# A change to a kernel

A Trainium2 kernel in raw Bass. Each change is traced through the code before it is run; then its result is given, and at the end why.

## The inputs

From the reference program:

~~~python
D_MODEL = 1024
BATCH = 1
SEQ = 1024
DEPTH = 1
DEC_BATCH = 8
DEC_SEQ = 4
PAST_LEN = 8192
PAGE_SIZE = 128
SSM_D_INNER = 1536
SSM_HEAD_DIM = 64
SSM_HEADS = SSM_D_INNER // SSM_HEAD_DIM
SSM_GROUPS = 4
SSM_HEADS_PER_GROUP = SSM_HEADS // SSM_GROUPS
SSM_STATE = 128
SSM_CONV = 4
SSM_CHUNK = 128
SSM_CONV_DIM = SSM_D_INNER + 2 * SSM_GROUPS * SSM_STATE
GM_WIDTH = 512
GM_GROUPS = 4
GM_GROUP_DIM = GM_WIDTH // GM_GROUPS
GM_CHUNK = 128
IN_DIM = SSM_D_INNER + SSM_CONV_DIM + SSM_HEADS + 2 * GM_WIDTH
MEM_LEN = 256
MEM_HEADS = 4
MEM_HEAD_DIM = D_MODEL // MEM_HEADS
MOE_GROUPS = 4
MOE_EXPERTS_PER_GROUP = 4
MOE_EXPERTS = MOE_GROUPS * MOE_EXPERTS_PER_GROUP
MOE_TOP_K = 2
MOE_D_FF = 512
MOE_BLOCK = 128
NORM_EPS = 1e-6
kernel_name = 'hybrid_ssd_gmlp_hmoe_decode_step'
~~~

The reference program's inputs, by name, type and shape:

~~~text
x_prompt: float32 [1, 1024, 1024]
x_sample: float32 [8, 4, 1024]
mem_prompt: float32 [1, 256, 1024]
state_ssm: float32 [1, 8, 24, 64, 128]
state_conv: float32 [1, 8, 3, 2560]
cache_mem_k: float32 [1, 8, 256, 4, 256]
cache_mem_v: float32 [1, 8, 256, 4, 256]
norm_mix: float32 [1, 1024]
w_in: float32 [1, 1024, 5144]
conv_w: float32 [1, 4, 2560]
conv_b: float32 [1, 2560]
dt_bias: float32 [1, 24]
a_log: float32 [1, 24]
d_skip: float32 [1, 24]
ssm_norm: float32 [1, 1536]
w_a_proj: float32 [1, 1536, 1024]
gm_ln_g: float32 [1, 512]
gm_ln_b: float32 [1, 512]
gm_ws: float32 [1, 4, 128, 128]
gm_bs: float32 [1, 4, 128]
w_b_proj: float32 [1, 512, 1024]
w_gate: float32 [1, 1024, 2048]
b_gate: float32 [1, 2048]
w_out: float32 [1, 1024, 1024]
norm_mem: float32 [1, 1024]
norm_memkv: float32 [1, 1024]
w_mem_q: float32 [1, 1024, 1024]
w_mem_k: float32 [1, 1024, 1024]
w_mem_v: float32 [1, 1024, 1024]
w_mem_o: float32 [1, 1024, 1024]
norm_ffn: float32 [1, 1024]
w_router_group: float32 [1, 1024, 4]
b_router_group: float32 [1, 4]
w_router_expert: float32 [1, 1024, 16]
b_router_expert: float32 [1, 4, 4]
w_expert_gate: float32 [1, 16, 1024, 512]
w_expert_up: float32 [1, 16, 1024, 512]
w_expert_down: float32 [1, 16, 512, 1024]
norm_final: float32 [1024]
~~~

## The kernel

This version passes the check below. Parts that the changes do not touch are left out, as marked.

~~~python
from contextlib import ExitStack
import numpy as np
import concourse.bass as bass
import concourse.mybir as mybir
from concourse.alu_op_type import AluOpType as ALU
ACT = mybir.ActivationFunctionType
AX = mybir.AxisListType.X
F32 = mybir.dt.float32
I32 = mybir.dt.int32
U32 = mybir.dt.uint32
F32R = mybir.dt.float32r
P = 128
BANK = 512
D = 1024
SEQ = 1024
NB, LS = 8, 4
NS = NB * LS
T = SEQ + NS
NC = SEQ // P
NT = NC + 1
TP = NT * P
DK = D // P
# ... lines 23 to 28 left out
XF = DI // P
GM = 512
GMF = GM // P
ML, MH, MD = 256, 4, 256
MT = ML // P
# ... lines 34 to 48 left out
    def __init__(self, eng, sem, base=0):
        self.eng, self.sem, self.base, self.n = eng, sem, base, 0
# ... lines 51 to 58 left out
class Prog:
    def __init__(self, nc, d, out, stages):
        self.nc, self.d, self.out, self.stages = nc, d, out, stages
        self.ctx = ExitStack()
        self.names, self.sems, self.n_out = [], [], 0
    def sb(self, name, shape, dt=F32, ctx=None):
        if name in self.names:
            name = f"{name}_{len(self.names)}"
        self.names.append(name)
        return (ctx or self.ctx).enter_context(self.nc.sbuf_tensor(name, list(shape), dt))
    def sb_at(self, name, shape, dt=F32, ctx=None):
        t = self.sb(name, shape, dt, ctx)
        return t, self.nc.sbuf_base - int(np.prod(shape[1:])) * 4
    def alias(self, name, shape, at):
        return self.nc.alloc_sbuf_tensor_at(name, list(shape), F32R, offset=at)
# ... lines 74 to 80 left out
    def sem(self, name):
        s = self.nc.alloc_semaphore(name)
        self.sems.append(s)
        return s
    def keep_busy(self, bank, n):
        for _ in range(n):
            self.nc.tensor.matmul(self.psum[:, bank, 0:P], self.ident[:], self.ident[:], start=True, stop=True)
# ... lines 88 to 92 left out
MERGED_AT = 197952
OUT_PARTS_AT = 120032
OUT_LAST_AT = 181472
# ... lines 96 to 101 stand in the diff
def stage_constants(g, first):
    nc, d = g.nc, g.d
    ps = g.psum
# ... lines 105 to 134 left out
def stage_norm(g, tag, x, gain, dst, tiles, x_dram=None):
    nc, ps = g.nc, g.psum
# ... lines 137 to 139 left out
    with ExitStack() as ctx:
# ... lines 141 to 150 left out
        s_tr = g.sem(tag + "_turned")
# ... lines 152 to 170 left out
        def _(act):
# ... lines 172 to 179 left out
            for t in range(tiles):
                q = t % ring
                if t >= ring:
                    act.wait_ge(s_tr, t - ring + 1)
                nc.scalar.activation(xn[:, q, :], x[:, t, :], ACT.Copy, scale=rstd[:, t:t + 1]).then_inc(s_xn, 1)
        @block.tensor
        def _(pe):
            for t in range(tiles):
# ... lines 188 to 194 left out
                tr.then_inc(s_tr, 1)
        @block.vector
        def _(dve):
            for t in range(tiles):
                q = t % ring
                dve.wait_ge(s_tr, t + 1)
# ... lines 201 to 204 left out
    nc.tensor.matmul(out, ah, w_h, start=start, stop=False)
    nc.tensor.matmul(out, ah, w_l, start=False, stop=False)
# ... lines 207 to 219 left out
        self.w, w_at = g.sb_at("r_w", [P, 2, DK, BANK], ctx=ctx)
        self.turned = TurnedIn(g, w_at)
# ... lines 222 to 258 left out
def stage_rows(g, first):
    nc, ps = g.nc, g.psum
# ... lines 261 to 264 left out
    TA, TB = 6, 3
    HS = 32
    with ExitStack() as ctx:
        g.sb("r_w_offset", [P, 40], ctx=ctx)
        wh = g.sb("r_w_high", [P, DK, BANK], F32R, ctx=ctx)
        wl = g.sb("r_w_low", [P, DK, BANK], F32R, ctx=ctx)
# ... lines 271 to 284 left out
        ah, al = g.acs_parts
        s_at, s_ahr, s_alr, s_ast = (g.sem("r_acs_" + n) for n in ("turned", "high", "low", "stored"))
        s_sq, s_ms, s_xr, s_xn, s_tr, s_xz = (g.sem("r_x_" + n) for n in (
# ... lines 288 to 291 left out
        s_mm = g.sem("r_product")
        s_ev = g.sem("r_evacuated")
# ... lines 294 to 305 left out
        s_wh, s_wl, s_wf = g.sem("r_w_high_ready"), g.sem("r_w_low_ready"), g.sem("r_w_parts_used")
# ... lines 307 to 309 left out
        PW, VB = 4, 5
# ... lines 311 to 318 left out
        def turned(c):
# ... lines 320 to 356 left out
        def _(pe):
# ... lines 358 to 385 left out
            def product(j, c):
# ... lines 387 to 449 left out
        def _(act):
# ... lines 451 to 474 left out
            def w_high(j):
                if j:
                    act.wait_ge(s_w[j % 2], 16 * ((j + 1) // 2))
                for p in range(PW):
                    if j and p < PW - 1:
                        act.wait_ge(s_wf, (j - 1) * (PW - 1) + p + 1)
                    elif j:
                        act.wait_ge(s_mm, j * NT - 1)
                    nc.scalar.activation(piece(wh, p), raw(j, p), ACT.Copy).then_inc(s_wh, 1)
# ... lines 484 to 551 left out
        def _(dve):
# ... lines 553 to 558 left out
            def normed(t):
                dve.wait_ge(s_xr, t + 1)
                nc.vector.scalar_tensor_tensor(x[:, t % RING, :], x[:, t % RING, :], xs[:, t:t + 1], gr,
                                               ALU.mult, ALU.mult).then_inc(s_xn, 1)
# ... lines 563 to 569 left out
            def w_low(j):
                for p in range(PW):
                    w_low_piece(j, p)
# ... lines 573 to 667 left out
def stage_turned(g, first):
    nc, ps = g.nc, g.psum
    hh, hl = g.hT_high, g.hT_low
    WT, GB = 6, 7
    with ExitStack() as ctx:
        w, s_w = first.w, first.s_w
        wh = g.sb("t_w_high", [P, 2, DK, P], F32R, ctx=ctx)
        wl = g.sb("t_w_low", [P, 2, DK, P], F32R, ctx=ctx)
# ... lines 676 to 683 left out
        s_mm = g.sem("t_product")
        s_wh, s_wl = g.sem("t_w_high_ready"), g.sem("t_w_low_ready")
# ... lines 686 to 688 left out
        s_st = g.sem("t_state_in")
# ... lines 690 to 912 left out
def stage_ssd(g):
    nc, ps = g.nc, g.psum
# ... lines 915 to 923 left out
    with ExitStack() as ctx:
# ... lines 925 to 944 left out
        wh = g.sb("s_w_high", [P, 2, DK, P], F32R, ctx=ctx)
        wl = g.sb("s_w_low", [P, 2, DK, P], F32R, ctx=ctx)
# ... lines 947 to 951 left out
        s_tx, s_yo, s_rb, s_yd, s_st, s_yt = (g.sem("s_" + x) for x in (
# ... lines 953 to 961 left out
        s_wh, s_wl = g.sem("s_w_high_ready"), g.sem("s_w_low_ready")
# ... lines 963 to 1042 left out
        def _(pe):
            def front(c, gg):
                n, q = c * 4 + gg, gg % 2
                xb = xin[:, gg]
                pe.wait_ge(s_in[gg], c * 32 + 32)
                pe.wait_ge(s_xr, n)
                pe.wait_ge(s_ye, n)
                for j in range(4):
                    tr = nc.tensor.transpose(ps[:, TR, j * P:(j + 1) * P], xb[:, j, :], g.ident[:])
                tr.then_inc(s_tx, 1)
                pe.wait_ge(s_y1, n)
                pe.wait_ge(s_h, n + 1)
                nc.tensor.matmul(ps[:, YO, XW:XW + P], xb[:, 3, :], xb[:, 4, :], start=True, stop=True)
                nc.tensor.matmul(ps[:, YO, 0:XW], xb[:, 4, :], h[:, gg, :], start=True, stop=True).then_inc(s_yo, 1)
                pe.wait_ge(s_dl[q], c * 96 + (gg // 2) * 48 + 48)
                pe.wait_ge(s_mn, n)
                for j in range(2):
                    mm = nc.tensor.matmul(ps[:, RB + j, 0:XW], dec[:, q, DW_:DW_ + P], dec[:, q, j * XW:(j + 1) * XW],
                                          start=True, stop=True)
                mm.then_inc(s_rb, 1)
# ... lines 1063 to 1118 left out
        def _(act):
# ... lines 1120 to 1149 left out
            def write(c, gg):
                n, q = c * 4 + gg, gg % 2
                act.wait_ge(s_yt, n + 1)
                act.wait_ge(s_yst[q], c * 32 + (gg // 2) * 16)
                for j in range(3):
                    f = 3 * gg + j
                    a = nc.scalar.activation(yst[:, q, j, :], ps[:, TR, j * P:(j + 1) * P],
                                             ACT.Copy, scale=g.vecb[:, gain + f:gain + f + 1])
                a.then_inc(s_ye, 1)
            def read(c, s):
# ... lines 1160 to 1198 left out
        def _(dve):
# ... lines 1200 to 1211 left out
            def front(c, gg):
                n, q = c * 4 + gg, gg % 2
                dve.wait_ge(s_yo, n + 1)
                nc.vector.tensor_tensor(cbm[:, q, :], ps[:, YO, XW:XW + P], g.tri[:], ALU.mult).then_inc(s_cbm, 1)
                if not (isinstance(c, int) and c == 0 and gg < 2):
                    dve.wait_ge(s_yz, n - 1)
                nc.vector.tensor_tensor(hd(y[:, q, :]), hd(ps[:, YO, 0:XW]),
                                        last(g.eacs[:, c, gg * R:(gg + 1) * R], HD), ALU.mult).then_inc(s_y1, 1)
# ... lines 1220 to 1250 left out
        def _(pool):
            def hd(ap):
                return ap.rearrange("p (r d) -> p r d", d=HD)
            def front(c, gg):
                n, q = c * 4 + gg, gg % 2
                pool.wait_ge(s_xr, n + 1)
                pool.wait_ge(s_st, n + 1)
                nc.gpsimd.tensor_tensor(hd(xdd[:, q, :]), hd(xrb[:, q, 0:XW]),
                                        last(g.dte[:, c, gg * R:(gg + 1) * R], HD), ALU.mult).then_inc(s_xdd, 1)
                pool.wait_ge(s_yo, n + 1)
                pool.wait_ge(s_h, n + 1)
                nc.gpsimd.tensor_tensor(hd(h[:, gg, :]), hd(h[:, gg, :]),
                                        last(g.etot[:, c, gg * R:(gg + 1) * R], HD), ALU.mult).then_inc(s_hd, 1)
# ... lines 1264 to 1295 left out
        self.ah = g.alias("first_act_high", [P, DK, P], at + (NT + 6) * D * 4)
        self.al = g.alias("first_act_low", [P, DK, P], at + (NT + 7) * D * 4)
        piece = [P, 2, BANK]
        self.wh = [g.alias(f"v_w_high{p}", piece, OUT_PARTS_AT + p * 8192) for p in range(3)]
        self.wl = [g.alias(f"v_w_low{p}", piece, OUT_PARTS_AT + p * 8192 + 4096) for p in range(3)]
# ... lines 1301 to 1303 left out
        self.s_wh, self.s_wl, self.s_ah, self.s_al = (alloc("first_out_" + n) for n in (
            "w_high", "w_low", "act_high", "act_low"))
def stage_sample_merge(g, top, query_w, query_raw, out):
    nc, ps, d, c = g.nc, g.psum, g.d, NC
    XW = R * HD
    gain = VEC["ssm_norm"]
    RING, PT, GR, HK = 7, 3, 3, XF // 2
# ... lines 1311 to 1320 left out
    TB, ST, BB = 0, 5, 2
    E0, D0, M0, S0, K0 = 0, XF * NB, XF * NB + H, XF * NB + H + NB, XF * NB + H + NB + R
    with ExitStack() as ctx:
# ... lines 1324 to 1337 left out
        wh = g.alias("m_w_high", [P, XF, P], at)
        wl = g.alias("m_w_low", [P, XF, P], at + XF * P * 4)
# ... lines 1340 to 1375 left out
        s_ht, s_hc, s_hd, s_st, s_hn, s_yo, s_yd = (g.sem("q_" + x) for x in (
# ... lines 1377 to 1389 left out
        s_wh, s_wl = g.sem("m_w_high_ready"), g.sem("m_w_low_ready")
# ... lines 1391 to 1507 left out
        def _(pe):
# ... lines 1509 to 1620 left out
            def product(f, banks, w, first, last_=False):
# ... lines 1622 to 1654 left out
        def _(act):
# ... lines 1656 to 1697 left out
            def w_high(f, k, to):
                act.wait_ge(s_w[k], f * 16 + 16)
                nc.scalar.activation(to[:, half(k)], wa[:, half(k)], ACT.Copy, scale=0.5).then_inc(s_wh, 1)
# ... lines 1701 to 1725 left out
            def first_high(f):
# ... lines 1727 to 1741 left out
        def _(dve):
# ... lines 1743 to 1841 left out
            def w_low(f, k, to):
                dve.wait_ge(s_wh, f * 2 + k + 1)
                stt(to[1][:, half(k)], wa[:, half(k)], 0.5, to[0][:, half(k)].bitcast(F32), ALU.mult, ALU.subtract).then_inc(s_wl, 1)
# ... lines 1845 to 1862 left out
            def first_low(f):
# ... lines 1864 to 1884 left out
def stage_out_query(g, x, w, qT, qT_at, mem, out):
    nc, ps, d = g.nc, g.psum, g.d
    wv = d["w_out"][0].rearrange("(k p) n -> p k n", p=P)
    wq = d["w_mem_q"][0].rearrange("(k p) n -> p k n", p=P)
    PW, MB, TB = 4, 4, 6
    QC = P // NS
    with ExitStack() as ctx:
        wh, wls = out.wh, (out.wl, out.wl_second)
        al = g.R1_low
        ah = g.sb("v_act_high", [P, DK, TP], F32R, ctx=ctx)
# ... lines 1895 to 1904 left out
        s_z, s_mm, s_ad, s_ah, s_al, s_wh, s_wl, s_wf = (g.sem("v_" + n) for n in (
            "x_padded", "product", "added", "act_high", "act_low", "w_high", "w_low", "w_parts_used"))
        s_sq, s_ms, s_rs, s_xn, s_tr, s_hh, s_hl = (g.sem("v_" + n) for n in (
# ... lines 1908 to 1920 left out
        def turned(c):
# ... lines 1922 to 1971 left out
        def _(pe):
            def sample_product(j, n):
# ... lines 1974 to 1979 left out
                mm.then_inc(s_mm, 1)
            def product(j, c):
                n = order(j, c)
                first = j == 0 and c == 0
                if j == 0 and c:
                    pe.wait_ge(s_al, c)
                if j and c == 0:
                    pe.wait_ge(s_al, NC)
                if n >= MB:
                    pe.wait_ge(s_ad, n - MB + 1)
                for k in range(2 * out.EARLY if first else 0, DK):
                    if c == 0 and k % 2 == 0:
                        pe.wait_ge(s_wl, PW * j + k // 2 + 1)
# ... lines 1993 to 1997 left out
                mm.then_inc(s_mm, 1)
            def turn(c):
# ... lines 2000 to 2004 left out
                tr.then_inc(s_tr, 1)
# ... lines 2006 to 2040 left out
        def _(act):
            act.sem_inc(s_pf, 2)
            act.sem_inc(s_wh, PW)
            def w_high(j, p):
                if j:
                    act.wait_ge(s_w[j][p], 16)
                if j and p < PW - 1:
                    act.wait_ge(s_wf, p + 1)
                elif j:
                    act.wait_ge(s_mm, NT)
                nc.scalar.activation(wh[p][:], w[:, 2 * p:2 * p + 2, :], ACT.Copy).then_inc(s_wh, 1)
            def high(c):
                for k, part in out.parts:
                    op = nc.scalar.activation(ah[:, k, cols(c)], part[:, :, cols(c)], ACT.Copy)
                op.then_inc(s_ah, 1)
            def square(c):
                act.wait_ge(s_ad, order(1, c) + 1)
                if c >= 2:
                    act.wait_ge(s_tr, c - 1)
                nc.scalar.activation(xn[:, c % 2, :], x[:, c, :], ACT.Square, accum_out=ss[:, c:c + 1]).then_inc(s_sq, 1)
            def h_high(c):
                act.wait_ge(s_tr, c + 1)
                nc.scalar.activation(ah[:, :, cols(c)], turned(c), ACT.Copy).then_inc(s_hh, 1)
            def q_high(i, q):
                act.wait_ge(s_uw[q], i * 16 + 16)
                nc.scalar.activation(uh[:, q], uw[:, q], ACT.Copy).then_inc(s_uh, 1)
            def write(i, q):
                act.wait_ge(s_um, i * 2 + q + 1)
                nc.scalar.activation(qT[:, i * 2 + q, 0:T].rearrange("p (n t) -> p n t", t=SLAB),
                                     ps[:, 3 * q:3 * q + 3, 0:SLAB], ACT.Copy).then_inc(s_pf, 1)
# ... lines 2071 to 2075 left out
            act.wait_ge(s_mm, order(1, NC) + 1)
            act.wait_ge(s_al, NC)
# ... lines 2078 to 2089 left out
            act.wait_ge(s_tr, NT)
            for t in range(MT):
                act.wait_ge(mem.s_mem[t], 16)
                nc.scalar.activation(xn[:, t, :], mem.rows[:, t, :], ACT.Square, accum_out=mss[:, t:t + 1]).then_inc(mem.s_sq, 1)
# ... lines 2094 to 2096 left out
        def _(dve):
            dve.sem_inc(s_ul, 2)
            dve.sem_inc(s_wl, out.EARLY)
            def w_low(j, p):
                dve.wait_ge(s_wh, j * PW + p + 1)
                nc.vector.tensor_tensor(wls[j][p][:], w[:, 2 * p:2 * p + 2, :], wh[p][:].bitcast(F32),
                                        ALU.subtract).then_inc(s_wl, 1)
            def low(c):
                dve.wait_ge(s_ah, c if c else NC)
# ... lines 2106 to 2108 left out
                op.then_inc(s_al, 1)
            def add_sample(j, n):
                dve.wait_ge(s_mm, n + 1)
# ... lines 2112 to 2117 left out
            def add(j, c):
                n = order(j, c)
                dve.wait_ge(s_mm, n + 1)
# ... lines 2121 to 2124 left out
            def normed(c):
                dve.wait_ge(s_rs, c + 1)
                nc.vector.scalar_tensor_tensor(xn[:, c % 2, :], x[:, c, :], ss[:, c:c + 1], gr[:],
                                               ALU.mult, ALU.mult).then_inc(s_xn, 1)
            def h_low(c):
                dve.wait_ge(s_hh, c + 1)
                nc.vector.tensor_tensor(al[:, :, cols(c)], turned(c), ah[:, :, cols(c)].bitcast(F32),
                                        ALU.subtract).then_inc(s_hl, 1)
            def q_low(f, q):
                dve.wait_ge(s_uh, f + 1)
                nc.vector.tensor_tensor(ul[:, q], uw[:, q], uh[:, q].bitcast(F32), ALU.subtract).then_inc(s_ul, 1)
# ... lines 2136 to 2146 left out
            dve.wait_ge(s_mm, order(1, NC) + 1)
            w_low(1, PW - 1)
            dve.wait_ge(s_wl, 2 * PW)
# ... lines 2150 to 2164 left out
            dve.wait_ge(mem.s_gr, 16)
            for t in range(MT):
                dve.wait_ge(mem.s_rs, t + 1)
                nc.vector.scalar_tensor_tensor(mem.rows[:, t, :], mem.rows[:, t, :], mss[:, t:t + 1], mem.gain,
                                               ALU.mult, ALU.mult).then_inc(mem.s_xn, 1)
class MemoryIn:
    EARLY = 3
    def __init__(self, g, rows_at, w_at):
# ... lines 2173 to 2175 left out
        self.w = g.alias32("km_w", [P, self.EARLY, 2, BANK], w_at)
        self.s_mem = [g.sem(f"k_mem_loaded{t}") for t in range(MT)]
        self.s_gr, self.s_w = g.sem("k_gain_loaded"), g.sem("k_first_w_loaded")
        self.s_sq, self.s_ms, self.s_rs, self.s_xn = (g.sem("k_" + x) for x in ("squared", "mean", "rstd", "normed"))
    def load(self, sp):
        d = self.g.d
        for t in range(MT):
            sp.dma_start(self.rows[:, t, :], d["mem_prompt"][0][t * P:(t + 1) * P, :]).then_inc(self.s_mem[t], 16)
        sp.dma_start(self.gain, self.g.flat["norm_memkv"].partition_broadcast(P)).then_inc(self.s_gr, 16)
# ... lines 2185 to 2191 stand in the diff
    with ExitStack() as ctx:
        w = g.sb("k_w", [P, RING, 2, BANK], ctx=ctx)
        wh = g.sb("k_w_high", [P, 2, DK, BANK], F32R, ctx=ctx)
        wl = g.sb("k_w_low", [P, 2, DK, BANK], F32R, ctx=ctx)
        mr = first.rows
        krp, mh, ml_ = g.mem_scratch[2:]
# ... lines 2198 to 2205 stand in the diff
        def raw(i):
            return (first.w[:, i] if i < first.EARLY else w[:, i % RING]).rearrange("p k n -> p (k n)")
# ... lines 2208 to 2215 left out
        def _(sp):
            def load_w(i):
                j, p = i // PW, i % PW
# ... lines 2219 to 2222 left out
            for i in range(first.EARLY, 4 * PW):
                load_w(i)
            sp.wait_ge(s_ev, 4)
# ... lines 2226 to 2233 stand in the diff
                pe.wait_ge(first.s_xn, t + 1)
                for k in range(DK):
                    tr = nc.tensor.transpose(ps[:, KT + 2 * t + k // 4, (k % 4) * P:(k % 4 + 1) * P],
                                             mr[:, t, k * P:(k + 1) * P], g.ident[:])
                tr.then_inc(s_mt, 1)
            def product(n):
                j, t = n // MT, n % MT
                pe.wait_ge(s_ml, min(n + 1, MT))
                if n >= 4:
                    pe.wait_ge(s_ev, n - 3)
                for k in range(DK):
                    if t == 0 and k % 2 == 0:
                        pe.wait_ge(s_wl, PW * j + k // 2 + 1)
                    mm = matmul3(nc, ps[:, PB + n % 4, :], mh[:, k, t * P:(t + 1) * P], ml_[:, k, t * P:(t + 1) * P],
                                 wh[:, j % 2, k, :], wl[:, j % 2, k, :], k == 0, k == DK - 1)
                mm.then_inc(s_mm, 1)
            for t in range(MT):
                turn_mem(t)
            for n in range(6):
                product(n)
            pe.wait_ge(s_ev, 4)
            for k in range(DK):
                for t in range(MT):
                    at = (k % 2) * ML + t * P
                    tr = nc.tensor.transpose(ps[:, KT + k // 2, at:at + P], krp[:, t, k * P:(k + 1) * P], g.ident[:])
# ... lines 2259 to 2266 stand in the diff
                i = j * PW + p
                loaded(act, i)
                if j >= 2:
                    act.wait_ge(s_mm, MT * (j - 1))
                nc.scalar.activation(part(wh, j, p), raw(i), ACT.Copy).then_inc(s_wh, 1)
            def read(n):
                j, t = n // MT, n % MT
                act.wait_ge(s_mm, n + 1)
                dst = (krp, vr)[j // 2][:, t, (j % 2) * BANK:(j % 2 + 1) * BANK]
                nc.scalar.copy(dst, ps[:, PB + n % 4, :]).then_inc(s_ev, 1)
            w_high(0, 0)
            for t in range(MT):
                act.wait_ge(s_mt, t + 1)
                nc.scalar.activation(mh[:, :, t * P:(t + 1) * P], turned(t), ACT.Copy).then_inc(s_mh, 1)
                w_high(0, t + 1)
            w_high(0, 3)
            for p in range(PW):
                w_high(1, p)
            for n in range(8):
                read(n)
                if n in (1, 3):
                    for p in range(PW):
                        w_high(n // 2 + 2, p)
# ... lines 2290 to 2296 stand in the diff
                i = j * PW + p
                dve.wait_ge(s_wh, i + 1)
                nc.vector.tensor_tensor(part(wl, j, p), raw(i), part(wh, j, p).bitcast(F32), ALU.subtract).then_inc(s_wl, 1)
            w_low(0, 0)
            for t in range(MT):
                dve.wait_ge(s_mh, t + 1)
                nc.vector.tensor_tensor(ml_[:, :, t * P:(t + 1) * P], turned(t),
                                        mh[:, :, t * P:(t + 1) * P].bitcast(F32), ALU.subtract).then_inc(s_ml, 1)
                w_low(0, t + 1)
            w_low(0, 3)
            dve.wait_ge(s_wl, PW)
            for j in range(1, 4):
                for p in range(PW):
# ... lines 2310 to 2317 stand in the diff
    S, PT, O, KS, SS, OS = 0, 2, 3, 4, 6, 7
    PAIRS = NC * 2
    with ExitStack() as ctx:
        pr = g.sb("b_p", [P, 2, 2, ML], ctx=ctx)
        pT = g.sb("b_pT", [P, 2, 2, ML], ctx=ctx)
# ... lines 2323 to 2328 left out
        kTs = g.sb("d_kT", [P, DK, ML], ctx=ctx)
        prs = g.sb("d_p", [P, ML], ctx=ctx)
# ... lines 2331 to 2333 left out
        s_k = [g.sem(f"d_k_loaded{i}") for i in range(2)]
        s_v = [g.sem(f"d_v_loaded{i}") for i in range(2)]
# ... lines 2336 to 2341 stand in the diff
        block = ctx.enter_context(nc.Block("attention"))
        @block.sync
        def _(sp):
# ... lines 2345 to 2353 left out
                load(vs, v_in, n, s_v)
            wv = d["w_mem_o"][0].rearrange("(k p) n -> p k n", p=P)
# ... lines 2356 to 2361 stand in the diff
        @block.tensor
        def _(pe):
            def scores(m):
                c, p = m // 2, m % 2
                if m >= 2:
                    pe.wait_ge(s_e, 2 * (m - 1))
                for i in range(2):
                    h = 2 * p + i
                    for k in range(2):
                        mm = nc.tensor.matmul(ps[:, S + m % 2, i * ML:(i + 1) * ML], qT[:, 2 * h + k, c * P:(c + 1) * P],
                                              kT[:, 2 * h + k, :], start=(k == 0), stop=(k == 1))
                mm.then_inc(s_s, 1)
# ... lines 2374 to 2406 left out
            def sample_scores(n):
                pe.wait_ge(t_kv, n + 1)
                pe.wait_ge(t_pc, n)
                for h in range(MH):
                    for k in range(2):
                        mm = nc.tensor.matmul(ps[h * NS:(h + 1) * NS, SS, 0:ML], qT[:, 2 * h + k, SEQ:T],
                                              kTs[:, 2 * h + k, :], start=(k == 0), stop=(k == 1))
                mm.then_inc(t_s, 1)
# ... lines 2415 to 2419 left out
            def sample_values(n):
                pe.wait_ge(t_pc, n + 1)
                pe.wait_ge(s_v[n % 2], 16 * (n // 2 + 1))
                for t in range(MT):
                    for h in range(MH):
                        mm = nc.tensor.matmul(ps[h * NS:(h + 1) * NS, OS, 0:MD], pTs[:, t, h * NS:(h + 1) * NS],
# ... lines 2426 to 2432 stand in the diff
                    scores(m + 1)
                turn(m)
# ... lines 2435 to 2440 left out
                values(m)
                if m % 2 == 0:
# ... lines 2443 to 2449 stand in the diff
            for k in range(2):
                tr = nc.tensor.transpose(ps[:, SS, k * P:(k + 1) * P], prs[:, k * P:(k + 1) * P], g.ident[:])
            tr.then_inc(t_ot, 1)
            g.keep_busy(S, 4)
        @block.scalar
        def _(act):
            def exp(m):
                for i in range(2):
# ... lines 2458 to 2460 left out
                    nc.scalar.activation(pr[:, m % 2, i, :], ps[:, S + m % 2, i * ML:(i + 1) * ML], ACT.Exp,
                                         bias=nb[:, m % 2, i:i + 1], scale=SCALE,
                                         accum_out=sm[:, m % 2, i:i + 1]).then_inc(s_e, 1)
            def write(m):
                c, p = m // 2, m % 2
                act.wait_ge(s_o, m + 1)
                nc.scalar.copy(oT[:, 4 * p:4 * p + 4, c * P:(c + 1) * P],
                               ps[:, O, :].rearrange("p (k t) -> p k t", t=P)).then_inc(s_oc, 1)
            def keys(n):
                act.wait_ge(t_tr, 2 * n + 1)
                act.wait_ge(t_s, n)
                nc.scalar.copy(kTs[:, 0:DK // 2, :].rearrange("p k m -> p (k m)"),
                               ps[:, KS:KS + 2, :].rearrange("p b t -> p (b t)")).then_inc(t_ka, 1)
            def sample_exp(n):
                act.wait_ge(t_nb, n + 1)
                nc.scalar.activation(prs[:], ps[:, SS, 0:ML], ACT.Exp, bias=st[:, 1:2], scale=SCALE,
                                     accum_out=st[:, 2:3]).then_inc(t_e, 1)
            exp(0)
            for m in range(PAIRS):
                n = m // 2
                if m % 2 == 0 and n:
                    sample_exp(n - 1)
                if m + 1 < PAIRS:
# ... lines 2484 to 2491 stand in the diff
                q = m % 2
                dve.wait_ge(s_s, m + 1)
                nc.vector.reduce_max(mx[:, q, :], ps[:, S + q, :].rearrange("p (i m) -> p i m", i=2), AX).then_inc(s_mx, 1)
                dve.wait_ge(s_mx, m + 1)
                nc.vector.tensor_scalar(nb[:, q, :], mx[:, q, :], -SCALE, None, ALU.mult).then_inc(s_nb, 1)
            def normed(m):
                q = m % 2
                dve.wait_ge(s_e, 2 * m + 2)
                nc.vector.reciprocal(ri[:, q, :], sm[:, q, :]).then_inc(s_ri, 1)
                dve.wait_ge(s_ri, m + 1)
                nc.vector.tensor_tensor(pr[:, q], pr[:, q], last(ri[:, q, :], ML), ALU.mult).then_inc(s_pn, 1)
# ... lines 2503 to 2507 left out
            def keys(n):
                dve.wait_ge(t_tr, 2 * n + 2)
                dve.wait_ge(t_s, n)
                nc.vector.tensor_copy(kTs[:, DK // 2:DK, :].rearrange("p k m -> p (k m)"),
                                      ps[:, KS:KS + 2, :].rearrange("p b t -> p (b t)")).then_inc(t_kv, 1)
            def sample_soft(n):
                dve.wait_ge(t_s, n + 1)
                nc.vector.reduce_max(st[:, 0:1], ps[:, SS, 0:ML], AX).then_inc(t_mx, 1)
# ... lines 2516 to 2520 left out
                nc.vector.tensor_scalar(prs[:], prs[:], st[:, 3:4], own[:, n:n + 1], ALU.mult, ALU.mult).then_inc(t_pn, 1)
            def sample_copy(n):
# ... lines 2523 to 2534 stand in the diff
                    sample_soft(n - 1)
                if m + 1 < PAIRS:
                    front(m + 1)
# ... lines 2538 to 2540 left out
                if m + 1 < PAIRS:
                    normed(m + 1)
                if m % 2 == 0:
# ... lines 2544 to 2555 stand in the diff
    NQ = 32
    QG = P // NQ
    NCOL = NBLK + 1
    QC = P // NS
    PAIRS = 2 * NT
    MORE, BASE = 2048, 32768
# ... lines 2562 to 2570 stand in the diff
        hT = g.sb("o_hT", [P, 2, DK, P], ctx=ctx)
        ss = g.sb("o_ss", [P, NT], ctx=ctx)
        lq = g.sb("o_logits_by_group", [P, P], ctx=ctx)
# ... lines 2574 to 2623 left out
        s_mm, s_ad, s_ah, s_al, s_wh, s_wl, s_wf = (g.sem("o_" + n) for n in (
            "product", "added", "act_high", "act_low", "w_high", "w_low", "w_parts_used"))
        s_sq, s_ms, s_rstd, s_xg = g.sem("o_squares"), g.sem("o_means"), g.sem("o_rstd_ready"), g.sem("o_xg_ready")
        s_tr, s_ha, s_hd, s_lt = g.sem("o_turned"), g.sem("o_hT_even"), g.sem("o_hT_odd"), g.sem("o_tile_logits")
# ... lines 2628 to 2672 left out
        def _(pool):
# ... lines 2674 to 2699 left out
            nc.gpsimd.tensor_tensor(vals, mid(tok[:], 2), inls, ALU.subtract).then_inc(s_pv, 1)
# ... lines 2701 to 2707 left out
        def _(pe):
            def sample_product(j, n):
# ... lines 2710 to 2715 left out
                mm.then_inc(s_mm, 1)
            def product(j, c, between=()):
                n = j * (NT + 1) + c
                if j == 0:
                    pe.wait_ge(s_al, c + 1)
                if n >= MB:
                    pe.wait_ge(s_ad, n - MB + 1)
                for k in range(DK):
                    if c == 0 and k % 2 == 0:
                        pe.wait_ge(s_wl, PW * j + k // 2 + 1)
# ... lines 2726 to 2732 left out
                mm.then_inc(s_mm, 1)
            def turn(t):
# ... lines 2735 to 2740 left out
                tr.then_inc(s_tr, 1)
# ... lines 2742 to 2750 left out
            def folded(t):
                if t == 0:
                    pe.wait_ge(s_fold, 1)
# ... lines 2754 to 2760 stand in the diff
            pe.wait_ge(s_w, 64)
            sample_product(1, NT)
            for i in range(1, NT - 1):
                product(1, at(i))
# ... lines 2765 to 2770 left out
            product(1, NC - 1, ((1, turn, NT - 3), (3, folded, NT - 5), (3, logits, NT - 4), (6, turn, NT - 2)))
# ... lines 2772 to 2798 left out
        def _(act):
            def w_high(j, p):
                if j and p < PW - 1:
                    act.wait_ge(s_wf, p + 1)
                elif j:
                    act.wait_ge(s_mm, NC)
                nc.scalar.activation(piece(wh, p), piece(w[:, j], p), ACT.Copy).then_inc(s_wh, 1)
            def act_high(c):
                nc.scalar.activation(tile(ah, c), tile(act_T, c), ACT.Copy).then_inc(s_ah, 1)
# ... lines 2808 to 2813 left out
            def turned(i):
                act.wait_ge(s_tr, i + 1)
                if i >= 2:
                    act.wait_ge(s_lg, i - 1)
# ... lines 2818 to 2826 stand in the diff
                w_high(1, p)
            for i in range(NT - 1):
                square(i)
                if i >= 2 and i % 2 == 0:
                    turned(i - 2)
            turned(NT - 3)
            square(NT - 1)
            turned(NT - 1)
# ... lines 2835 to 2839 left out
        def _(dve):
            ch = Chain(dve, s_v)
            tt, ts = nc.vector.tensor_tensor, nc.vector.tensor_scalar
            def w_low(j, p):
                dve.wait_ge(s_wh, j * PW + p + 1)
                tt(piece(wl, p), piece(w[:, j], p), piece(wh, p).bitcast(F32), ALU.subtract).then_inc(s_wl, 1)
            def act_low(c):
                dve.wait_ge(s_ah, c + 1)
                tt(tile(al, c), tile(act_T, c), tile(ah, c).bitcast(F32), ALU.subtract).then_inc(s_al, 1)
            def add_sample(j, n):
                dve.wait_ge(s_mm, n + 1)
# ... lines 2851 to 2854 left out
            def add(j, c):
                n = j * (NT + 1) + c
                dve.wait_ge(s_mm, n + 1)
                o = x[:, c, j * BANK:(j + 1) * BANK]
                tt(o, o, ps[:, n % MB, :], ALU.add).then_inc(s_ad, 1)
            def normed(i):
                t = at(i)
                dve.wait_ge(s_rstd, i + 1)
                if i >= 2:
                    dve.wait_ge(s_tr, i - 1)
                    dve.wait_ge(s_xst[i % 2], 16 * (i // 2))
                nc.vector.scalar_tensor_tensor(xg[:, i % 2, :], x[:, t, :], ss[:, t:t + 1], gr[:],
                                               ALU.mult, ALU.mult).then_inc(s_xg, 1)
# ... lines 2868 to 2872 left out
            def turned(t):
                dve.wait_ge(s_tr, t + 1)
# ... lines 2875 to 2881 left out
            def first_of(o, vals, top):
                ch.done(tt(o, vals, tile4(top), ALU.is_equal))
# ... lines 2884 to 2897 stand in the diff
                    for p in range(PW):
                        w_low(1, p)
# ... lines 2900 to 2903 left out
            normed(0)
            for i in range(1, NT - 1):
# ... lines 2906 to 2908 left out
                if i >= 2 and i % 2:
                    turned(i - 2)
# ... lines 2911 to 2927 left out
            tt(t4[:], gl, tile4(mx[:, 0, :]), ALU.subtract).then_inc(s_v, 1)
# ... lines 2929 to 2942 left out
            tt(sc[:, 0, :], mx[:, 2, :], mx[:, 1, :], ALU.subtract).then_inc(s_x, 1)
# ... lines 2944 to 2992 left out
            tt(ge[:, :, 0:NCOL], last(blk[:], NCOL), mid(step[:, 0:NCOL], PAIRS), ALU.is_equal).then_inc(s_ge, 1)
# ... lines 2994 to 2998 left out
            tt(ohp[:, NT:PAIRS], last(inl[:, NT:PAIRS], P), mid(lane[:], NT), ALU.is_equal).then_inc(s_oh, 1)
# ... lines 3000 to 3004 left out
PC = DK * FF // 2
PIECES = 6
# ... lines 3007 to 3020 left out
def stage_experts(g, m):
    nc, ps, d = g.nc, g.psum, g.d
    X, GA, UP, HT, DN, SPREAD = 0, 2, 3, 4, 5, 7
    with ExitStack() as ctx:
        raw, s_w = g.pieces, g.s_piece
        g.sb("e_w_offset", [P, 56], ctx=ctx)
        wh = g.sb("e_w_high", [P, PIECES, PC], F32R, ctx=ctx)
        wl = g.sb("e_w_low", [P, PIECES, PC], F32R, ctx=ctx)
# ... lines 3029 to 3071 left out
        s_ly, s_lo, s_lms, s_lrs = ([g.sem(f"e_{w}_{n}") for w in ("before", "last")] for n in (
            "ready", "stored", "mean", "rstd"))
# ... lines 3074 to 3078 left out
        s_wh, s_wl, s_dh, s_dl, s_xt, s_xh, s_xl, s_g, s_u, s_sg, s_h, s_ht, s_hh, s_hl, s_dn, s_oc, s_o, s_of = (
# ... lines 3080 to 3232 left out
        def _(pe):
# ... lines 3234 to 3241 left out
            def product(bank, ah, al, p, kt, n, col, split, w=(wh, wl)):
# ... lines 3243 to 3349 left out
        def _(act):
            def copy_(dst, src):
                return nc.scalar.activation(dst, src, ACT.Copy)
            def turned(b):
# ... lines 3354 to 3461 left out
        def _(dve):
            def turned(b):
# ... lines 3464 to 3516 left out
            def last_low():
                for i in range(DW):
                    dve.wait_ge(s_dh, (NE - 1) * DW + i + 1)
                    nc.vector.tensor_tensor(wl_l[:, i, :], raw_l[:, i, :], wh_l[:, i, :].bitcast(F32),
                                            ALU.subtract).then_inc(s_dl, 1)
# ... lines 3522 to 3560 left out
            def normed(i):
                c = order[i]
                n = rows_of(c)
                dve.wait_ge(s_rs, rstds[i])
                nc.vector.scalar_tensor_tensor(x[c][0:n], x[c][0:n], ss[0:n, c:c + 1], gf[0:n],
                                               ALU.mult, ALU.mult).then_inc(s_y, 1)
# ... lines 3567 to 3602 left out
def build(nc, d, out, stages=99):
# ... lines 3604 to 3618 left out
    with g.ctx as top:
# ... lines 3620 to 3637 left out
        g.R1, g.R2 = (b.rearrange("p (t n) -> p t n", n=D) for b in (big1, big2))
        g.R1T, g.R2T = (b.rearrange("p (k t) -> p k t", t=TP) for b in (big1, big2))
        g.R1_low = g.alias("R1_low", [P, DK, TP], big_at)
# ... lines 3641 to 3700 left out
        with ExitStack() as at:
            qT, qT_at = g.sb_at("qT", [P, DK, T], ctx=at)
            kT, kT_at = g.sb_at("kT", [P, DK, ML], ctx=at)
            vr = g.sb("vr", [P, MT, D], ctx=at)
            mem = MemoryIn(g, kT_at, MEM_W_AT)
            stage_out_query(g, g.R2, query_raw, qT, qT_at, mem, out_first)
# ... lines 3707 to 3720 stand in the diff
_OUTS = [("y_p", (1, SEQ, D)), ("y_s", (NB, LS, D)), ("ssm_p", (1, 1, H, HD, N)), ("conv_p", (1, 1, CONV - 1, CD)),
         ("mk", (1, 1, ML, MH, MD)), ("mv", (1, 1, ML, MH, MD)), ("ssm_s", (1, NB, H, HD, N)),
         ("conv_s", (1, NB, CONV - 1, CD)), ("gv", (1, NB, LS, GM))]
# ... lines 3724 to 3745 left out
~~~

## The check

Each version is built for the chip and then run in the instruction-level simulator with its race detector on. The run must end, and the outputs must be finite and agree with the reference within bounds. A version can fail by a data race, a semaphore race, a deadlock, NaN or inf, wrong values, a read of memory that it has not written, or a refusal by the build. The simulator fills memory that was never written with NaN and refuses most reads of bytes that still belong to an earlier tile.

## Change 1, to the kernel above

~~~diff
--- before.py
+++ after.py
@@ -96,6 +96,8 @@
 SUMS_AT = 221696
 MEM_O_AT = 196576
 MEM_W_AT = 215360
+MEM_O_PARTS_AT = 95456
+MEM_O_ACT_AT = 128224
 VEC_A = CONV * CF + CF
 VEC = {"norm_mix": 0, "norm_mem": 8, "norm_memkv": 16, "norm_ffn": 24, "b_gate": 32, "ssm_norm": 48}
 VEC_B = 60
@@ -2185,7 +2187,7 @@
         wk = d["w_mem_k"][0].rearrange("(k p) n -> p k n", p=P)
         for p in range(self.EARLY):
             sp.dma_start(self.w[:, p], wk[:, 2 * p:2 * p + 2, 0:BANK]).then_inc(self.s_w, 16)
-def stage_memory(g, kT, vr, first):
+def stage_memory(g, qT, kT, vr, first):
     nc, ps, d = g.nc, g.psum, g.d
     wkv = [d[n][0].rearrange("(k p) n -> p k n", p=P) for n in ("w_mem_k", "w_mem_v")]
     KT, PB, RING, PW = 0, 4, 4, 4
@@ -2198,8 +2200,8 @@
         s_w = [g.sem(f"k_w_loaded{i}") for i in range(RING)]
         s_st = [g.sem(f"k_rows_stored{i}") for i in range(2)]
         s_mt, s_mh, s_ml = (g.sem("k_" + x) for x in ("mem_turned", "mem_high", "mem_low"))
-        s_wh, s_wl, s_mm, s_ev, s_tr, s_ka = (g.sem("k_" + x) for x in (
-            "w_high", "w_low", "product", "read", "turned", "kT_lower"))
+        s_wh, s_wl, s_mm, s_ev, s_tr, s_ka, s_kb = (g.sem("k_" + x) for x in (
+            "w_high", "w_low", "product", "read", "turned", "kT_lower", "kT_upper"))
         block = ctx.enter_context(nc.Block("memory"))
         def turned(t):
             return ps[:, KT + 2 * t:KT + 2 * t + 2, :].rearrange("p b (k m) -> p (b k) m", m=P)
@@ -2226,8 +2228,7 @@
             sp.dma_start(g.out["mk"].rearrange("(t p) n -> p t n", p=P), krp).then_inc(s_st[0], 16)
             sp.wait_ge(s_ev, 8)
             sp.dma_start(g.out["mv"].rearrange("(t p) n -> p t n", p=P), vr[:]).then_inc(s_st[1], 16)
-            for i in range(2):
-                sp.wait_ge(s_st[i], 16)
+            sp.wait_ge(s_st[0], 16)
         @block.tensor
         def _(pe):
             def turn_mem(t):
@@ -2259,8 +2260,12 @@
             tr.then_inc(s_tr, 1)
             for n in range(6, 8):
                 product(n)
-            pe.wait_ge(s_ev, 5)
-            g.keep_busy(PB, 18)
+            pe.wait_ge(s_ka, 1)
+            pe.wait_ge(s_kb, 1)
+            for h in range(2):
+                for k in range(2):
+                    nc.tensor.matmul(ps[:, KT, h * ML:(h + 1) * ML], qT[:, 2 * h + k, 0:P], kT[:, 2 * h + k, :],
+                                     start=(k == 0), stop=(k == 1))
         @block.scalar
         def _(act):
             def w_high(j, p):
@@ -2290,7 +2295,7 @@
                 if n == 6:
                     act.wait_ge(s_tr, 1)
                     nc.scalar.copy(kT[:, 0:DK // 2, :].rearrange("p k m -> p (k m)"),
-                                   ps[:, KT:KT + 2, :].rearrange("p b t -> p (b t)"))
+                                   ps[:, KT:KT + 2, :].rearrange("p b t -> p (b t)")).then_inc(s_ka, 1)
         @block.vector
         def _(dve):
             def w_low(j, p):
@@ -2310,8 +2315,9 @@
                     w_low(j, p)
             dve.wait_ge(s_tr, 1)
             nc.vector.tensor_copy(kT[:, DK // 2:DK, :].rearrange("p k m -> p (k m)"),
-                                  ps[:, KT + 2:KT + 4, :].rearrange("p b t -> p (b t)"))
-def stage_attention(g, qT, kT, vr, oT, mem_o):
+                                  ps[:, KT + 2:KT + 4, :].rearrange("p b t -> p (b t)")).then_inc(s_kb, 1)
+    return s_st[1]
+def stage_attention(g, qT, kT, vr, oT, mem_o, v_stored, o_parts):
     nc, ps, d = g.nc, g.psum, g.d
     k_in = d["cache_mem_k"][0].rearrange("b m h e -> b m (h e)")
     v_in = d["cache_mem_v"][0].rearrange("b m h e -> b m (h e)")
@@ -2336,6 +2342,9 @@
         s_s, s_mx, s_nb, s_e, s_ri, s_pn, s_pt, s_pc, s_o, s_oc = (g.sem("b_" + x) for x in (
             "scores", "max", "nbias", "exp", "rsum", "p_normed", "p_turned", "pT_ready", "values", "o_written"))
         s_mo = g.sem("d_mem_o_loaded")
+        s_ah, s_wh = g.sem("d_first_act_high"), g.sem("d_mem_o_high")
+        ow_high, ow_low, first_high = o_parts[0], o_parts[1], o_parts[2][:, :, 0:P]
+        first_low = g.R1_low[:, :, 0:P]
         t_own, t_tr, t_ka, t_kv, t_s, t_mx, t_nb, t_e, t_ri, t_pn, t_pt, t_pc, t_o, t_or, t_ot = (g.sem("d_" + x) for x in (
             "own_tokens", "k_turned", "kT_lower", "kT_upper", "scores", "max", "nbias", "exp", "rsum", "p_normed",
             "p_turned", "pT_ready", "values", "o_rows", "o_turned"))
@@ -2356,6 +2365,7 @@
             for j in range(2):
                 sp.dma_start(mem_o[:, j], wv[:, :, j * BANK:(j + 1) * BANK]).then_inc(s_mo, 16)
             sp.wait_ge(s_mo, 32)
+            sp.wait_ge(v_stored, 16)
         @block.gpsimd
         def _(pool):
             nc.gpsimd.memset(oT[:, :, T:TP], 0.0)
@@ -2426,7 +2436,7 @@
                                               vs[:, n % 2, t, h * MD:(h + 1) * MD],
                                               start=(n == 0 and t == 0), stop=(n == NB - 1 and t == MT - 1))
                 mm.then_inc(t_o, 1)
-            scores(0)
+            pe.sem_inc(s_s, 1)
             for m in range(PAIRS):
                 n = m // 2
                 if m + 1 < PAIRS:
@@ -2443,7 +2453,6 @@
                     turn_keys(n, 1)
                     if n:
                         sample_values(n - 1)
-            g.keep_busy(S, 5)
             sample_turn(NB - 1)
             sample_values(NB - 1)
             pe.wait_ge(t_or, 1)
@@ -2484,8 +2493,18 @@
                     exp(m + 1)
                 if m % 2 == 0:
                     keys(n)
-                write(m)
+                if m < PAIRS - 1:
+                    write(m)
             sample_exp(NB - 1)
+            def w_high(p):
+                nc.scalar.activation(ow_high[:, 2 * p:2 * p + 2, :], mem_o[:, 0, 2 * p:2 * p + 2, :], ACT.Copy).then_inc(s_wh, 1)
+            act.wait_ge(s_mo, 32)
+            act.wait_ge(t_s, NB)
+            w_high(0)
+            write(PAIRS - 1)
+            nc.scalar.activation(first_high, oT[:, :, 0:P], ACT.Copy).then_inc(s_ah, 1)
+            w_high(1)
+            w_high(2)
         @block.vector
         def _(dve):
             def front(m):
@@ -2523,12 +2542,12 @@
                 dve.wait_ge(t_pt, n + 1)
                 dve.wait_ge(t_o, n)
                 nc.vector.tensor_copy(pTs[:].rearrange("p t l -> p (t l)"), ps[:, SS, 0:ML]).then_inc(t_pc, 1)
+            front(0)
+            normed(0)
             for h in range(MH):
                 op = nc.vector.tensor_copy(own[h * NS:(h + 1) * NS, :], g.rowmask[:])
             op.then_inc(t_own, 1)
             dve.wait_ge(t_own, 1)
-            front(0)
-            normed(0)
             for m in range(PAIRS):
                 n = m // 2
                 if m % 2 == 0 and n:
@@ -2544,12 +2563,16 @@
                     keys(n)
             sample_soft(NB - 1)
             sample_copy(NB - 1)
+            dve.wait_ge(s_wh, 1)
+            nc.vector.tensor_tensor(ow_low[:, 0:2, :], mem_o[:, 0, 0:2, :], ow_high[:, 0:2, :].bitcast(F32), ALU.subtract)
             dve.wait_ge(t_o, NB)
             nc.vector.tensor_copy(prs[:], ps[:, OS, 0:MD]).then_inc(t_or, 1)
+            dve.wait_ge(s_ah, 1)
+            nc.vector.tensor_tensor(first_low, oT[:, :, 0:P], first_high.bitcast(F32), ALU.subtract)
             dve.wait_ge(t_ot, 1)
             nc.vector.tensor_copy(oT[:, :, SEQ:T].rearrange("p (h k) t -> p h k t", k=2),
                                   ps[:, SS, 0:2 * P].rearrange("p (k h t) -> p h k t", k=2, t=NS))
-def stage_o_router(g, act_T, w, x, m):
+def stage_o_router(g, act_T, w, x, m, o_parts):
     nc, ps, d = g.nc, g.psum, g.d
     NR = NG + NE
     PW, MB, TQ, LG, PR, CN, TB = 4, 4, 4, 6, 7, 0, 1
@@ -2562,9 +2585,10 @@
     BF16 = mybir.dt.bfloat16
     with ExitStack() as ctx:
         g.sb("o_w_offset", [P, 56], ctx=ctx)
-        wh = g.sb("o_w_high", [P, DK, BANK], F32R, ctx=ctx)
-        wl = g.sb("o_w_low", [P, DK, BANK], F32R, ctx=ctx)
-        ah = g.sb("o_act_high", [P, DK, TP], F32R, ctx=ctx)
+        w_at = g.sb_at("o_w_place", [P, 2 * DK * BANK], ctx=ctx)[1]
+        a_at = g.sb_at("o_act_place", [P, DK * TP], ctx=ctx)[1]
+        assert (w_at, a_at) == (MEM_O_PARTS_AT, MEM_O_ACT_AT)
+        wh, wl, ah = o_parts
         al = g.R1_low
         gr = g.sb("o_gain", [P, D], ctx=ctx)
         xg = g.sb("o_xg", [P, 2, D], ctx=ctx)
@@ -2754,7 +2778,6 @@
                 pe.wait_ge(s_lq, t + 1)
                 c = at(t) * NR
                 nc.tensor.matmul(ps[:, LG, c:c + NR], lq[:], fold[:], start=True, stop=True).then_inc(s_lt, 1)
-            g.keep_busy(LG, 14)
             for c in range(NC):
                 product(0, c)
             sample_product(0, NC)
@@ -2818,9 +2841,9 @@
                 to = DK // 2 if i == NT - 1 else DK
                 nc.scalar.copy(hT[:, i % 2, 0:to].rearrange("p k t -> p (k t)"),
                                ps[:, TQ:TQ + to // 4, :].rearrange("p b t -> p (b t)")).then_inc(s_ha, 1)
-            act_high(0)
-            for p in range(PW):
-                w_high(0, p)
+            act.sem_inc(s_ah, 1)
+            act.sem_inc(s_wh, PW - 1)
+            w_high(0, PW - 1)
             for c in range(1, NC):
                 act_high(c)
             for p in range(PW):
@@ -2884,14 +2907,16 @@
                 ch.done(tt(o, o, mid(prio[:], NT), ALU.mult))
                 ch.done(nc.vector.tensor_reduce(sc[:, 3, :], o, AX, ALU.max))
                 ch.done(tt(o, o, tile4(sc[:, 3, :]), ALU.is_equal))
+            dve.sem_inc(s_al, 1)
+            dve.sem_inc(s_wl, 1)
+            for p in range(1, PW):
+                w_low(0, p)
+            act_low(1)
             nc.vector.memset(wr[:, :, NR:NQ], 0.0).then_inc(s_wz, 1)
             for i in range(QG):
                 op = nc.vector.tensor_copy(fold[i * NQ:(i + 1) * NQ, :], g.ident[i * NQ:(i + 1) * NQ, i * NQ:i * NQ + NR])
             op.then_inc(s_fold, 1)
-            act_low(0)
-            for p in range(PW):
-                w_low(0, p)
-            for c in range(1, NC):
+            for c in range(2, NC):
                 act_low(c)
             for c in range(NC):
                 if c == NC - 1:
@@ -3707,14 +3732,17 @@
             g.sems.extend([out_first.s_wh, out_first.s_wl, out_first.s_ah, out_first.s_al])
             if stages < 5:
                 return
-            stage_memory(g, kT, vr, mem)
+            v_stored = stage_memory(g, qT, kT, vr, mem)
             mem_o = g.alias32("a_w", [P, 2, DK, BANK], MEM_O_AT)
-            stage_attention(g, qT, kT, vr, g.R1T, mem_o)
+            o_parts = (g.alias("o_w_high", [P, DK, BANK], MEM_O_PARTS_AT),
+                       g.alias("o_w_low", [P, DK, BANK], MEM_O_PARTS_AT + DK * BANK * 4),
+                       g.alias("o_act_high", [P, DK, TP], MEM_O_ACT_AT))
+            stage_attention(g, qT, kT, vr, g.R1T, mem_o, v_stored, o_parts)
         g.renew_semaphores()
         with ExitStack() as mo:
             m = Tables(g, mo)
             place_pieces(g)
-            stage_o_router(g, g.R1T, mem_o, g.R2, m)
+            stage_o_router(g, g.R1T, mem_o, g.R2, m, o_parts)
             if stages < 7:
                 return
             stage_experts(g, m)
~~~

### Trace

1. Hunks, in order.
- New constants MEM_O_PARTS_AT = 95456 and MEM_O_ACT_AT = 128224.
- stage_memory takes qT and gains the semaphore s_kb.
- SP waits only for s_st[0]; s_st[1] is returned as v_stored.
- PE drops `pe.wait_ge(s_ev, 5)` and keep_busy. It waits for s_ka and s_kb, then computes scores(0) into bank KT = 0.
- The ACT kT copy increments s_ka, the DVE kT copy s_kb.
- Attention gains s_ah, s_wh and the aliases ow_high, ow_low, first_high, first_low (R1_low columns 0:128).
- Attention SP ends with `sp.wait_ge(v_stored, 16)`.
- `scores(0)` becomes `pe.sem_inc(s_s, 1)`; `keep_busy(S, 5)` goes.
- ACT defers write(15) and adds w_high(0..2) and the first_high copy.
- DVE moves front(0) and normed(0) ahead of the `own` copies, and adds ow_low piece 0 and first_low.
- The router takes wh, wl, ah from o_parts, with placeholders and an assert, and drops keep_busy(LG, 14).
- Router ACT and DVE pre-increment s_ah, s_wh, s_al, s_wl; memset and fold move later.
- build makes the aliases.

2. Early scores in stage_memory. The matmuls write ps[:, 0, 0:256] and ps[:, 0, 256:512] and read kT[:, 0:4]. The ACT copy reads banks 0 and 1 and writes kT[:, 0:4]; `pe.wait_ge(s_ka, 1)` orders both the bank reuse and the operand. The earlier readers of turned(0) in banks 0 and 1 finished before s_ml reached 2, which product(1) awaited. The h = 1 group starts after h = 0 is complete, and its start flag clears bits, not data (the Trainium skill, "PSUM — Partial Sum Buffer"). Indices match scores(0): c = 0, p = 0, bank S + 0 = 0. qT comes from the previous stage. Products 6 and 7 use banks 6 and 7, so bank 0 has no rival.

3. s_s counts. The pre-increment gives 1, and scores(m + 1) for m = 0..14 brings 2..16. front(m) waits for m + 1: front(0) passes at 1, front(15) at 16. front(0) reads bank 0, written in block "memory" by matmuls with no increment. The only ordering is the block boundary. What a boundary does to in-flight instructions is not printed, so this is a risk and not a finding.

4. Deferred mv store. The DMA reads vr, and no printed line of attention writes vr under its own name. `sp.wait_ge(v_stored, 16)` closes it inside attention, before `renew_semaphores` and before the `at` scope frees vr.

5. Removed keep_busy calls. `pe.wait_ge(s_ev, 5)` guarded only the dummy writes to bank PB. The other two calls carry no waits. Nothing real loses an order.

6. DVE reorder. front(0) needs s_s = 1, exp(0) needs s_nb, normed(0) needs s_e = 2. None of these needs `own`, and `dve.wait_ge(t_own, 1)` still precedes the loop. No cycle arises.

7. Deferring write(15). Could ACT's new waits block PE? `act.wait_ge(t_s, NB)`: sample_exp(7) already implies t_s = 8 through t_nb and sample_soft(7). `act.wait_ge(s_mo, 32)` depends on SP finishing its loads for n up to 7, whose slot waits are left out. After values(15), PE runs sample_turn(7), sample_values(7) and waits for t_or. The printed waits there are t_pc, s_v and t_or, none on s_oc = 16. DVE's `wait_ge(s_wh, 1)` is met by w_high(0), which needs nothing later from DVE. No deadlock shows. Bank O = 3 has no later printed writer.

8. Alias placement. The parts span 95456 + 2 × 16384 = 128224, which equals MEM_O_ACT_AT. The act alias is 8 × 1152 × 4 = 36864 bytes and ends at 165088. The placeholders have the sizes of the old tensors, 32768 and 36864 bytes, so router space is unchanged. The assert's values rest on allocations that are left out. During attention these bytes may overlap attention's own tiles. The addresses of those tiles are not printed, so the overlap cannot be settled. ow_low is written after `dve.wait_ge(s_wh, 1)` and inherits that order.

9. first_high reads `oT[:, :, 0:P]` on ACT. Who writes those bytes? write(0) writes oT[:, 0:4, 0:128] and write(1) writes oT[:, 4:8, 0:128], both on ACT, each with `.then_inc(s_oc, 1)`. This is a same-engine read after write. Does ACT wait on s_oc? No printed ACT line does. A transitive order could exist: values(m) must not overwrite bank O before write(m − 1) has read it, so PE needs s_oc ≥ m, in lines that are left out. write(15) then waits for `s_o ≥ 16`, given by values(15), which would follow s_oc ≥ 15. Since the passing kernel reuses the single bank O, that order must exist in some form, and it places write(0) and write(1) before the copy. write(15) itself touches oT[:, 4:8, 896:1024], disjoint from columns 0:128. Closed by `act.wait_ge(s_o, m + 1)` at m = 15.

10. first_low. It writes `g.R1_low[:, :, 0:P]` while reading `oT[:, :, 0:P]`. oT is g.R1T, a view of big1, and R1_low is an alias at big_at, apparently the same bytes, so the operation is in place like the router's act_low. `dve.wait_ge(s_ah, 1)` puts it after ACT's read. The last DVE copy writes columns 1024:1056 and the Pool memset 1056:1152, both disjoint from it. write(15) precedes first_high on ACT and covers other columns.

11. ow_low piece 0 reads mem_o[:, 0, 0:2] and ow_high[:, 0:2]. `dve.wait_ge(s_wh, 1)` follows w_high(0), which follows s_mo = 32, so the DMA data has landed. w_high(1) and w_high(2) write ow_high[:, 2:6], apart from what DVE reads.

12. Router counts. s_wh: 3, then 4 after w_high(0, 3), then 5..8. w_low(0, 1) waits for 2, w_low(0, 2) for 3, both met at once with data from attention; w_low(0, 3) waits for 4. s_wl: 1, then 2, 3, 4; product(0, 0) waits for 1, 2, 3, 4 at k = 0, 2, 4, 6. Piece p is taken as k = 2p..2p + 1, matching those waits. s_ah: 1, then c + 1 after act_high(c). s_al: 1, then 2 after act_low(1), up to 8. product(0, c) waits for c + 1. The counts equal the old ones. Is `dve.sem_inc` ordered with the waits it meets? Each stands first on its engine, before any engine-attached increment of that semaphore, so each value has one source. s_wz and s_fold are still incremented once.

13. Weighing. No fault follows from the printed lines. The open points are the overlap of the aliases with attention's tiles, the assert, and reliance on block boundaries. The riskiest new access is the write of ow_high, ow_low and first_high into bytes that attention may still use: `act.wait_ge(t_s, NB)` stands before all three, and write(15)'s `act.wait_ge(s_o, m + 1)` also stands before first_high; next is the read in step 9, closed through `act.wait_ge(s_o, m + 1)`. The forecast is a pass, with a data race as the likeliest alternative.

Verdict before the run: it passes the check (chance of passing: 66 in 100).

### Result

The version passed the check. It also gave the right result on a Trainium2 chip.

## Why change 1 passed

A near version read memory that it had not written, or went out of bounds:

~~~text
RuntimeError: Attempt to read data for sbuf tensor o_act_high (id: 189) accessed memory that's potentially conflicting with
  - d_act_high_10206 (line 73, 
~~~

From that version to this one (the hunks that bear on the fault; 2 others are left out):

~~~diff
--- before.py
+++ after.py
@@ -2344,7 +2344,5 @@
         s_mo = g.sem("d_mem_o_loaded")
         s_ah, s_wh = g.sem("d_first_act_high"), g.sem("d_mem_o_high")
-        ow_high = g.alias("d_mem_o_w_high", [P, DK, BANK], MEM_O_PARTS_AT)
-        ow_low = g.alias("d_mem_o_w_low", [P, DK, BANK], MEM_O_PARTS_AT + DK * BANK * 4)
-        first_high = g.alias("d_act_high", [P, DK, TP], MEM_O_ACT_AT)[:, :, 0:P]
+        ow_high, ow_low, first_high = o_parts[0], o_parts[1], o_parts[2][:, :, 0:P]
         first_low = g.R1_low[:, :, 0:P]
         t_own, t_tr, t_ka, t_kv, t_s, t_mx, t_nb, t_e, t_ri, t_pn, t_pt, t_pc, t_o, t_or, t_ot = (g.sem("d_" + x) for x in (
@@ -2588,8 +2586,8 @@
     with ExitStack() as ctx:
         g.sb("o_w_offset", [P, 56], ctx=ctx)
-        wh, wh_at = g.sb_at("o_w_high", [P, DK, BANK], F32R, ctx=ctx)
-        wl = g.sb("o_w_low", [P, DK, BANK], F32R, ctx=ctx)
-        ah, ah_at = g.sb_at("o_act_high", [P, DK, TP], F32R, ctx=ctx)
-        assert (wh_at, ah_at) == (MEM_O_PARTS_AT, MEM_O_ACT_AT)
+        w_at = g.sb_at("o_w_place", [P, 2 * DK * BANK], ctx=ctx)[1]
+        a_at = g.sb_at("o_act_place", [P, DK * TP], ctx=ctx)[1]
+        assert (w_at, a_at) == (MEM_O_PARTS_AT, MEM_O_ACT_AT)
+        wh, wl, ah = o_parts
         al = g.R1_low
         gr = g.sb("o_gain", [P, D], ctx=ctx)
@@ -3737,10 +3735,13 @@
             v_stored = stage_memory(g, qT, kT, vr, mem)
             mem_o = g.alias32("a_w", [P, 2, DK, BANK], MEM_O_AT)
-            stage_attention(g, qT, kT, vr, g.R1T, mem_o, v_stored)
+            o_parts = (g.alias("o_w_high", [P, DK, BANK], MEM_O_PARTS_AT),
+                       g.alias("o_w_low", [P, DK, BANK], MEM_O_PARTS_AT + DK * BANK * 4),
+                       g.alias("o_act_high", [P, DK, TP], MEM_O_ACT_AT))
+            stage_attention(g, qT, kT, vr, g.R1T, mem_o, v_stored, o_parts)
         g.renew_semaphores()
         with ExitStack() as mo:
             m = Tables(g, mo)
             place_pieces(g)
-            stage_o_router(g, g.R1T, mem_o, g.R2, m)
+            stage_o_router(g, g.R1T, mem_o, g.R2, m, o_parts)
             if stages < 7:
                 return
~~~

The easiest place to break was the hand-over from attention to the router. The router replaces `act_high(0)` by `act.sem_inc(s_ah, 1)`, so it never writes columns 0:128 of `ah`. Only attention's `nc.scalar.activation(first_high, oT[:, :, 0:P], ACT.Copy)` writes them. The rule comes from the simulator, as its message shows: most reads are refused while the bytes still belong to another tensor.

The near version wrote those bytes through `g.alias("d_act_high", ...)` and read them through a new tensor, `g.sb_at("o_act_high", ...)`, which its assert pinned to the same address. The message names this pair, `o_act_high` and `d_act_high_10206`. The reader is likely `product(0, 0)`; the message does not name it. The weight pieces written as `d_mem_o_w_high` and `d_mem_o_w_low` likely had the same split. In the kernel before the change, `act_high(0)` wrote the columns under the router's own name.

This version builds `o_parts` once in `build` and passes it to both stages. `first_high` is `o_parts[2][:, :, 0:P]`, and the router has `wh, wl, ah = o_parts`, so writer and reader share one tensor. `o_w_place` and `o_act_place` only reserve 32768 and 36864 bytes, and no printed line accesses them. The near version on a chip: not run.

The trace in hindsight. Step 12 carried the forecast: the pre-incremented counts equal the old ones. The trace missed the risk that the near version exposes. Step 1 records that the router takes its tensors from `o_parts`, but no step asks whether attention writes under the name that the router reads, and step 13 ranks other accesses highest. Steps 7, 8 and 9 rested on left-out lines, and step 3 on a block boundary whose effect is not printed; step 10 guessed that `R1_low` covers `big1`. The build settles the assert. The simulator reported no race at the block boundary or from alias overlap, and the chip run gave the right result.

To carry over. When a change moves a stage's first writes into the previous stage through a fixed-address alias, check that both stages use the same tensor object. An assert on equal addresses does not stop the simulator from refusing a read of bytes last written under another name.
